# Transformer block with forget-gated attention, pooling mix and gated feed-forward

A Trainium2 kernel in Tile, and a series of changes to it. Each change is traced through the code, then its result is given.

The kernel normalises hT, projects it to gates, v, q, k and a pooling input, runs eight heads of causal attention with row maxima, adds the output projection, and ends with a second norm and a gated feed-forward. Most matmul operands are split into a float32r tile h, usually copied by ScalarE, and a remainder l, so that three matmuls stand for one product. SBUF tiles come from three main tags, u (40 slots), hs (12) and aux (3), and PSUM tiles from one tag of 8; KAT[0], allocated in a line left out, is a u tile. The code runs under tc.manual_schedule(), with small closures in fill_q, bg and later interleaved between matmul groups. Tile derives the waits from tile accesses and returns a slot once every access to its tile is done.

## The inputs

The reference program's inputs, by name, type and shape:

~~~text
x: float32 [1, 1024, 1024]
meta_tokens: float32 [16, 1024]
norm1_w: float32 [1, 1024]
w_in: float32 [1, 1024, 2056]
b_fgate: float32 [1, 8]
q_norm_w: float32 [1, 64]
k_norm_w: float32 [1, 64]
w_pool: float32 [1, 4, 128, 128]
pool_scale: float32 [1, 512]
w_out: float32 [1, 1024, 1024]
norm2_w: float32 [1, 1024]
w_gate: float32 [1, 1024, 2816]
w_up: float32 [1, 1024, 2816]
w_down: float32 [1, 2816, 1024]
~~~

## The kernel

This version passes the check below. Parts that the changes do not touch are left out, as marked.

~~~python
from contextlib import ExitStack
import concourse.bass as bass
import concourse.tile as tile
from concourse import mybir
from concourse._compat import with_exitstack
FT = mybir.dt.float32
FR = mybir.dt.float32r
AF = mybir.ActivationFunctionType
OP = mybir.AluOpType
AX = mybir.AxisListType
D = 1024
KT = D // 128
META = 16
SEQ = 1024
L = META + SEQ
NH = 8
HD = 64
NP = NH // 2
FF = 2816
NF = FF // 128
ST = 9
EPS = 1e-6
BIG = 1e30
CH3 = ((0, 348), (348, 346), (694, 346))
CHQ = ((16, 512), (528, 512))
PRE = 0
RA, LW = 10, 4
NB = (3, 6)
CW, KW, SW, W1 = 2, 2, 3, 3
TL = (2, 3)
NKEEP = 16
LL, LS = 4, 2
LA = 3
MAXN = {0: (2, 0, 0), 1: (0, 2, 2, 2, 2, 2, 2)}
SUBV = 2
MID = 1
AGE = 2
FILL = [0] * 8 + [14 / 40] * 8
@with_exitstack
def block_kernel(ctx, tc, hT, n1w, w_f, w_v, w_u, w_qk, b_f, qnw, knw, w_pool, pscale, w_out, n2w, w_g, w_up, w_d, outT):
    nc = tc.nc
    U = ctx.enter_context(tc.tile_pool(name="U", bufs=1))
    DR = ctx.enter_context(tc.tile_pool(name="DR", bufs=1, space=bass.MemoryType.DRAM))
    PSP = ctx.enter_context(tc.tile_pool(name="PSP", bufs=8, space=bass.MemoryType.PSUM))
    ctx.enter_context(tc.manual_schedule())
    NU, NHS, NAUX = 40, 12, 3
    cnt = [0]
    def nm(s):
        cnt[0] += 1
        return f"{s}_{cnt[0]}"
    def ut(cols, dt=FT, s="u"):
        return U.tile([128, cols], dt, tag="u", bufs=NU, padded_shape=None, name=nm(s))
    def hs(cols, dt=FT, s="h"):
        return U.tile([128, cols], dt, tag="hs", bufs=NHS, name=nm(s))
    def ps(s="ps"):
        return PSP.tile([128, 512], FT, tag="ps", name=nm(s))
    def const(shape, dt, s):
        return U.tile(shape, dt, name=s, bufs=1)
    def f(ap):
        return ap.bitcast(FT)
    mm = nc.tensor.matmul
    V, A, G = nc.vector, nc.scalar, nc.gpsimd
    def table(i):
        A.add_instruction(mybir.InstLoadActFuncSet(name=nc.get_next_instruction_name(), engine=mybir.EngineType.Activation,
                                                   act_func_set_id=i, ins=[], outs=[]))
    onesf = const([128, 128], FT, "onesf")
    G.memset(onesf, 1.0)
    identf = hs(128, FT, "identf")
    G.affine_select(identf, onesf, pattern=[[1, 128]], compare_op=OP.is_equal, fill=0.0, base=0, channel_multiplier=-1)
    ident = const([128, 128], FR, "ident")
    V.tensor_copy(ident, identf)
    ones = const([128, 128], FR, "ones")
    V.tensor_copy(ones, onesf)
    tri = const([128, 128], FT, "tri")
    G.affine_select(tri, onesf, pattern=[[1, 128]], compare_op=OP.is_ge, fill=0.0, base=0, channel_multiplier=-1)
    bones = const([128, 128], FR, "bones")
    G.memset(f(bones), 0.0)
    for i in range(2):
        V.tensor_copy(bones[64 * i:64 * i + 64, 64 * i:64 * i + 64], onesf[64 * i:64 * i + 64, 0:64])
    maskA = const([128, 128], FR, "maskA")
    maskf = hs(128, FT, "maskf")
    G.memset(maskf, 0.0)
# ... lines 83 to 87 left out
    sel = const([16, 8], FT, "sel")
    V.tensor_copy(sel, onesf[:16, :8])
    G.affine_select(sel, sel, pattern=[[1, 8]], compare_op=OP.is_equal, fill=0.0, base=0, channel_multiplier=-1)
    sel2 = hs(8, FT, "sel2")
    G.affine_select(sel2[:16], onesf[:16, :8], pattern=[[1, 8]], compare_op=OP.is_equal, fill=0.0, base=8, channel_multiplier=-1)
    V.tensor_add(sel, sel, sel2[:16])
    n1 = const([128, KT], FT, "n1")
# ... lines 95 to 98 left out
    bfg = const([128, NH], FT, "bfg")
    nc.sync.dma_start(n1, n1w)
    def split_w(stage, cols, mk, he, le):
        h, l = mk(cols, FR, "wh"), mk(cols, FR, "wl")
        if he is A:
            A.activation(h, stage, AF.Copy)
        else:
            he.tensor_copy(h, stage)
        le.tensor_tensor(l, stage, f(h), op=OP.subtract)
        return h, l
    def load(src, cols, mk, eng=None):
        t = mk(cols, FT, "wst")
        (eng or nc.sync).dma_start(t, src)
        return t
    def aux(cols, dt=FT, s="ax"):
        return U.tile([128, cols], dt, tag="aux", bufs=NAUX, name=nm(s))
    def rsqrt_newton(g, t, tmp, e1=None):
        (e1 or V).tensor_tensor(tmp, t, g, op=OP.mult)
        V.scalar_tensor_tensor(tmp, tmp, -0.5, g, op0=OP.mult, op1=OP.mult)
        V.scalar_tensor_tensor(g, tmp, 1.5, g, op0=OP.add, op1=OP.mult)
    table(6)
    xh, xl = [], []
    sqacc = None
    wfs = const([128, KT, 16], FR, "wfs")
    fg_ps = [ps("fg") for _ in CH3]
    k0_ps = [ps("k0") for _ in CH3]
    wv = []
    def prep_v(i):
        s = load(w_v[:, 2 * i:2 * i + 2, :].rearrange("p k f -> p (k f)"), 1024, aux)
        wv.append(split_w(s, 1024, ut, A, V))
    wk0s = aux(1024, FT, "wk0s")
    wk0 = w_qk[1].rearrange("p k f -> p (k f)")
    wk0h, wk0l = ut(1024, FR, "wh"), ut(1024, FR, "wl")
    def wk0_split(W):
        A.activation(wk0h[:, W], wk0s[:, W], AF.Copy)
        V.tensor_tensor(wk0l[:, W], wk0s[:, W], f(wk0h)[:, W], op=OP.subtract)
    A.dma_start(wk0s[:, :128], wk0[:, :128])
    A.dma_start(wk0s[:, 128:], wk0[:, 128:])
    wf = hs(KT * 8, FT, "wf")
    A.dma_start(wf, w_f.rearrange("p k f -> p (k f)"))
    for k in range(KT):
        xs = ut(L, FT, "xs")
        if k == 0:
            for o, n in CH3:
                nc.sync.dma_start(xs[:, o:o + n], hT[:, 0, o:o + n])
        else:
            nc.sync.dma_start(xs, hT[:, k, :])
        if k == 0:
            wk0_split(slice(0, 128))
            wf3 = wf.rearrange("p (k f) -> p k f", k=KT)
        h, l = ut(L, FR, "xh"), ut(L, FR, "xl")
        for o, n in CH3 if k == 0 else [(0, L)]:
            A.activation(h[:, o:o + n], xs[:, o:o + n], AF.Copy, scale=n1[:, k:k + 1])
            V.scalar_tensor_tensor(l[:, o:o + n], xs[:, o:o + n], n1[:, k:k + 1], f(h)[:, o:o + n], op0=OP.mult, op1=OP.subtract)
            if k == 0 and o == 0:
                V.tensor_copy(wfs[:, :, 0:8], wf3)
                V.tensor_tensor(wfs[:, :, 8:16], wf3, f(wfs)[:, :, 0:8], op=OP.subtract)
        xh.append(h)
        xl.append(l)
        if k == 0:
            wk0_split(slice(128, 1024))
            sqacc = ut(L, FT, "sqacc")
            A.activation(sqacc, xs, AF.Square)
        else:
            sq = ut(L, FT, "sq")
            A.activation(sq, xs, AF.Square)
            G.tensor_tensor(sqacc, sqacc, sq, op=OP.add)
        s0, s1 = k == 0, k == KT - 1
        W = slice(128 * k, 128 * k + 128)
        for c, (o, n) in enumerate(CH3):
            mm(k0_ps[c][:, :n], wk0h[:, W], h[:, o:o + n], start=s0, stop=False)
            mm(k0_ps[c][:, :n], wk0l[:, W], h[:, o:o + n], start=False, stop=False)
            mm(fg_ps[c][:16, :n], wfs[:, k, :], h[:, o:o + n], start=s0, stop=False)
        for c, (o, n) in enumerate(CH3):
            mm(k0_ps[c][:, :n], wk0h[:, W], l[:, o:o + n], start=False, stop=s1)
            mm(fg_ps[c][:16, :n], wfs[:, k, :], l[:, o:o + n], start=False, stop=s1)
        if k == 3:
            for t, src in ((n2, n2w), (psc, pscale), (bfg, bass.AP(tensor=b_f.tensor, offset=b_f.offset, ap=[[0, 128], [1, NH]]))):
                A.dma_start(t, src)
            for t, src in ((qw, qnw), (kw, knw)):
                for i in range(2):
                    A.dma_start(t[64 * i:64 * i + 64], src)
        if k >= 4:
            prep_v(k - 4)
    V.tensor_scalar(kw, kw, 8.0, None, op0=OP.mult)
    fgT = ut(L, FT, "fgT")
    for c, (o, n) in enumerate(CH3):
        A.activation(fgT[:16, o:o + n], fg_ps[c][:16, :n], AF.Copy)
    v32 = [ut(1024, FT, "v32") for _ in range(5)]
    rcol = const([128, ST], FT, "rcol")
    def v_mm(j):
        sz = min(128, L - 128 * j)
        T = slice(128 * j, 128 * j + sz)
        p = ps("v")
        for k in range(KT):
            vh, vl = wv[k // 2]
            W = slice(512 * (k % 2), 512 * (k % 2) + 512)
            mm(p[:sz], xh[k][:, T], vh[:, W], start=k == 0, stop=False)
            mm(p[:sz], xh[k][:, T], vl[:, W], start=False, stop=False)
            mm(p[:sz], xl[k][:, T], vh[:, W], start=False, stop=k == KT - 1)
        return p
    def v_evac(j, p):
        sz = min(128, L - 128 * j)
        A.activation(v32[j // 2][:sz, 512 * (j % 2):512 * (j % 2) + 512], p[:sz], AF.Copy, scale=rcol[:sz, j:j + 1])
    vp = v_mm(0)
    acch, accl = split_w(sqacc, L, ut, A, V)
    rb = ut(L, FT, "rb")
    qrow = ut(L, FT, "qrow")
# ... lines 207 to 217 left out
    A.activation(rcol, qcol, AF.Ln)
    A.activation(rcol, rcol, AF.Exp, scale=-0.5)
    rsqrt_newton(rcol, qcol, rtmp)
    for c, (o, n) in enumerate(CH3):
        p = ps()
        mm(p[:, :n], ones, acch[:, o:o + n], start=True, stop=False)
        mm(p[:, :n], ones, accl[:, o:o + n], start=False, stop=True)
        V.tensor_scalar(qrow[:, o:o + n], p[:, :n], 1.0 / D, EPS, op0=OP.mult, op1=OP.add)
    q32, k32 = [None] * NP, [None] * NP
    later = []
    def qk_evac(p, n, cols, w, out):
        h, l, s = hs(n, FR, "sqh"), hs(n, FR, "sql"), hs(n, FT, "sq")
        A.activation(h, p[:, :n], AF.Square)
        A.activation(s, p[:, :n], AF.Square)
        V.tensor_tensor(l, s, f(h), op=OP.subtract)
        def rest():
            p2 = ps("ss")
            mm(p2[:, :n], bones, h, start=True, stop=False)
            mm(p2[:, :n], bones, l, start=False, stop=True)
            t, g, s2 = hs(n, FT, "t"), hs(n, FT, "g"), hs(n, FT, "s2")
            V.scalar_tensor_tensor(t, qrow[:, cols], 64.0 * EPS, p2[:, :n], op0=OP.mult, op1=OP.add)
            A.activation(g, t, AF.Ln)
            A.activation(g, g, AF.Exp, scale=-0.5)
            G.tensor_tensor(s2, t, g, op=OP.mult)
            def last():
                V.scalar_tensor_tensor(s2, s2, -0.5, g, op0=OP.mult, op1=OP.mult)
                V.scalar_tensor_tensor(g, s2, 1.5, g, op0=OP.add, op1=OP.mult)
                V.scalar_tensor_tensor(out, p[:, :n], w, g, op0=OP.mult, op1=OP.mult)
            later.append(last)
        later.append(rest)
    def run_later(now):
        for g in now:
            g()
# ... lines 251 to 258 left out
    KAT = []
    def gates():
# ... lines 261 to 300 left out
        for j in range(ST):
# ... lines 302 to 304 left out
            o = 128 * (j % 4)
            nc.tensor.transpose(pk.bitcast(FR)[:32, o:o + sz], kaf[:sz, 32 * j:32 * j + 32], ident[:sz, :sz])
            if j % 4 == 3 or j == ST - 1:
                A.activation(KAT[0][:32, 512 * (j // 4):512 * (j // 4) + o + sz], pk[:32, :o + sz], AF.Copy)
        yield
    order = [("q", 0)] + [(c, i) for i in range(1, NP - 1) for c in "kq"]
    order += [("u", g) for g in (3, 2, 1, 0)] + [("k", NP - 1), ("q", NP - 1)]
    staged = []
    def load_w(x):
        c, i = order[x]
        return load((w_u[i] if c == "u" else w_qk[2 * i + (c == "k")]).rearrange("p k f -> p (k f)"), 1024, aux)
    gt = gates()
    for j in range(2, ST):
# ... lines 318 to 322 left out
        if j == 2:
            A.activation(rb, qrow, AF.Ln)
            A.activation(rb, rb, AF.Exp, scale=-0.5)
            rtm = ut(L, FT, "rtm")
            rsqrt_newton(rb, qrow, rtm)
        if j == 6:
            staged.append(load_w(0))
        if j == 7:
            staged.append(load_w(1))
            wcur = split_w(staged.pop(0), 1024, ut, A, V)
    def proj_mm(w, o, n):
        wh, wl = w
        p = ps("pj")
        for k in range(KT):
            W = slice(128 * k, 128 * k + 128)
            mm(p[:, :n], wh[:, W], xh[k][:, o:o + n], start=k == 0, stop=False)
            mm(p[:, :n], wl[:, W], xh[k][:, o:o + n], start=False, stop=False)
            mm(p[:, :n], wh[:, W], xl[k][:, o:o + n], start=False, stop=k == KT - 1)
        return p
    pooled, late_u, psplit = [None] * 4, [], {}
    def pool(g, u):
        src = u
        for i in range(g + 1):
            w = 1 << i
            lo = 2 * w - 1
            dst = ut(L, FT, "uw")
            G.tensor_tensor(dst[:, lo:], src[:, lo:], src[:, lo - w:L - w], op=OP.add)
            src = dst
        pooled[g] = u[:, META:]
        def last():
            V.scalar_tensor_tensor(pooled[g], src[:, META:], 1.0 / (2 << g), pooled[g], op0=OP.mult, op1=OP.subtract)
        late_u.append(last)
    v_evac(ST - 1, vp)
    for x, (c, i) in enumerate(order):
        if x + 2 < len(order):
            staged.append(load_w(x + 2))
        if c == "u":
            t = ut(L, FT, "u")
        else:
            t = ut(L if c == "k" else SEQ, FT, c + "32")
            (k32 if c == "k" else q32)[i] = t
        if x + 1 == len(order):
            now, later[:] = later[:], []
            run_later(now)
            wps = aux(512, FT, "wps")
            nc.sync.dma_start(wps, w_pool.rearrange("p g f -> p (g f)"))
            pb = [ps("pj") for _ in CHQ]
            for k in range(KT):
                W = slice(128 * k, 128 * k + 128)
                for p, (o, n) in zip(pb, CHQ):
                    mm(p[:, :n], wcur[0][:, W], xh[k][:, o:o + n], start=k == 0, stop=False)
                    mm(p[:, :n], wcur[1][:, W], xh[k][:, o:o + n], start=False, stop=False)
                    mm(p[:, :n], wcur[0][:, W], xl[k][:, o:o + n], start=False, stop=k == KT - 1)
                if k % 2:
                    g = 3 - k // 2
                    psplit[g] = split_w(pooled[g], SEQ, ut, A, V)
                if k == 2:
                    now, later[:] = later[:], []
                    run_later(now)
                if k == 4:
                    wph, wpl = split_w(wps, 512, aux, A, V)
            for p, (o, n) in zip(pb, CHQ):
                qk_evac(p, n, slice(o, o + n), qw, t[:, o - META:o - META + n])
            break
        for o, n in CHQ if c == "q" else CH3:
            p = proj_mm(wcur, o, n)
            if o < 512 and n + o < 600 and x + 1 < len(order):
                wnext = split_w(staged.pop(0), 1024, ut, A, V)
            now, later[:] = later[:], []
            if o > 512 and late_u:
                late_u.pop(0)()
            if c == "u":
                V.tensor_tensor(t[:, o:o + n], p[:, :n], rb[:, o:o + n], op=OP.mult)
            else:
                a = o - META if c == "q" else o
                qk_evac(p, n, slice(o, o + n), kw if c == "k" else qw, t[:, a:a + n])
            run_later(now)
        if c == "u":
            pool(i, t)
        wcur = wnext
    mixp = [None] * 4
    def pool_map(g):
        ph, pl = psplit[g]
        h, l = ut(SEQ, FR, "mph"), ut(SEQ, FR, "mpl")
        W = slice(128 * g, 128 * g + 128)
        for b in range(2):
            S = slice(512 * b, 512 * b + 512)
            p = ps("pm")
            mm(p, wph[:, W], ph[:, S], start=True, stop=False)
            mm(p, wpl[:, W], ph[:, S], start=False, stop=False)
            mm(p, wph[:, W], pl[:, S], start=False, stop=True)
            A.activation(h[:, S], p, AF.Copy, scale=psc[:, g:g + 1])
            V.scalar_tensor_tensor(l[:, S], p, psc[:, g:g + 1], f(h)[:, S], op0=OP.mult, op1=OP.subtract)
        mixp[g] = (h, l)
    h2 = [None] * KT
    mixa = []
    def out_mm(mix, w, half):
        p = ps("o")
        S = slice(512 * half, 512 * half + 512)
        n = len(mix)
        for k in reversed(range(n)):
            h, l = mix[k]
            W = slice(128 * k, 128 * k + 128)
            mm(p, w[0][:, W], h[:, S], start=k == n - 1, stop=False)
            mm(p, w[1][:, W], h[:, S], start=False, stop=False)
            mm(p, w[0][:, W], l[:, S], start=False, stop=k == 0)
        return p
    fill_q = []
    split_done = []
    jobs = []
    def out_load(x):
        mix_of, ks, m, first = jobs[x]
        n = 128 * sum(k1 - k0 for k0, k1 in ks)
        s, o = (hs if n <= 512 else aux)(n, FT, "wos"), 0
        for k0, k1 in ks:
            nc.sync.dma_start(s[:, o:o + 128 * (k1 - k0)], w_out[m, :, k0:k1, :].rearrange("p k f -> p (k f)"))
            o += 128 * (k1 - k0)
        return s
    def h_load(x):
        if x < len(jobs) and jobs[x][3] and h2[jobs[x][2]] is None:
            h2[jobs[x][2]] = ut(SEQ, FT, "h2")
            nc.sync.dma_start(h2[jobs[x][2]], hT[:, jobs[x][2], META:])
    def out_split(s):
        n = s.shape[1]
        if n > 512:
            return split_w(s, n, aux, A, G)
        t = aux(2 * n, FR, "wo")
        h, l = t[:, :n], t[:, n:]
        A.activation(h, s, AF.Copy)
        G.tensor_tensor(l, s, f(h), op=OP.subtract)
        return h, l
    wo = {}
    def fill(n):
        while n and fill_q and fill_q[0][0] <= len(split_done):
            fill_q.pop(0)[1]()
            n -= 1
    def out_job(x, b, p=None):
        mix_of, ks, m, first = jobs[x]
        if b == 0:
            if x not in wo:
                wo[x] = out_split(out_load(x))
            for y in (x + 1, x + 2):
                if y < len(jobs) and y not in wo:
                    wo[y] = out_load(y)
            h_load(x)
            h_load(x + 1)
        p = out_mm(mix_of(), wo[x], b) if p is None else p
        S = slice(512 * b, 512 * b + 512)
        V.tensor_tensor(h2[m][:, S], p, h2[m][:, S], op=OP.add)
        if b == 1:
            wo.pop(x)
        elif x + 1 < len(jobs):
            wo[x + 1] = out_split(wo[x + 1])
    def out_fill(need, mix_of, ks, ms, first):
        for m in ms:
            x = len(jobs)
            jobs.append((mix_of, ks, m, first))
            fill_q.extend([(need, lambda x=x: out_job(x, 0)), (need, lambda x=x: out_job(x, 1))])
    vhb = []
    for i in range(2):
        vhb.append([ut(192 * nj, FR, "vh").rearrange("p (j c) -> p j c", c=192) for nj in (5, 4)])
        for t, nj in zip(vhb[i], (5, 4)):
            V.tensor_copy(t[:, :, 64:128], onesf[:, None, 0:64].to_broadcast([128, nj, 64]))
    Mc = [const([128, 4, 68], FR, f"Mc{i}") for i in range(2)]
    for t in Mc:
        G.memset(f(t), 0.0)
        V.tensor_copy(t[:, :, 64:66], onesf[:, 0:8].rearrange("p (a e) -> p a e", e=2))
    heads = {}
    SE = V
    def stack(h):
        q, k = q32[h // 2], k32[h // 2]
        dma = nc.sync.dma_start
        T, B = slice(0, 64), slice(64, 128)
        R, O = (T, B) if h % 2 == 0 else (B, T)
        t = []
        def start():
            t.extend([ut(SEQ, FR, "Q1"), ut(SEQ, FR, "Q2"), ut(L, FR, "K1"), ut(L, FR, "K2")])
            dma(f(t[1])[64:66], f(KAT[0])[4 * h + 2:4 * h + 4, :SEQ])
            dma(f(t[3])[64:68], f(KAT[0])[4 * h:4 * h + 4])
        def kc(o, n):
            C = slice(o, o + n)
            A.activation(t[2][R, C], k[R, C], AF.Copy)
            dma(f(t[3])[T, C], f(t[2])[R, C])
            if h % 2:
                dma(f(t[2])[T, C], f(t[2])[B, C])
        def qc(o, n):
            C = slice(o, o + n)
            A.activation(t[0][R, C], q[R, C], AF.Copy)
            dma(f(t[0])[O, C], f(t[0])[R, C])
        def ql(o, n):
            C = slice(o, o + n)
            SE.tensor_tensor(t[1][T, C], q[R, C], f(t[0])[R, C], op=OP.subtract)
        def kl(o, n):
            C = slice(o, o + n)
            SE.tensor_tensor(t[2][B, C], k[R, C], f(t[2])[R, C], op=OP.subtract)
            if o:
                heads[h] = tuple(t)
        bg.extend([start, lambda: kc(0, 520), lambda: kc(520, 520), lambda: qc(0, 512), lambda: qc(512, 512),
                   lambda: ql(0, 512), lambda: kl(0, 520), lambda: ql(512, 512), lambda: kl(520, 520)])
    def vsplit(h):
        for j, a, e in ((0, 0, 2), (2, 0, 2), (4, 0, 1), (5, 1, 2), (6, 0, 2), (8, 0, 1)):
            def piece(j=j, a=a, e=e):
                sz = min(128, L - 128 * j)
                src = v32[j // 2].rearrange("p (a c) -> p a c", c=512)[:sz, a:e, 64 * h:64 * h + 64]
                t, J = vhb[h % 2][j // 5], slice(j % 5, j % 5 + e - a)
                A.activation(t[:sz, J, 0:64], src, AF.Copy)
                G.tensor_tensor(t[:sz, J, 128:192], src, f(t)[:sz, J, 0:64], op=OP.subtract)
            bg.append(piece)
    bg = []
    def background(n):
        while n and bg:
            bg.pop(0)()
            n -= 1
    mparts = {}
    def mx_steps(h, b):
        Q1, Q2, K1, K2 = heads[h]
        mp = U.tile([128, 4, 3], FT, tag="mp", bufs=3, name=nm("mp"))
# ... lines 540 to 542 left out
        for a in range(4):
            i = 4 * b + a
            T = slice(128 * i, 128 * i + 128)
            Ls = META + 128 * (i + 1)
            nch = -(-Ls // 512)
            sizes = {1: [Ls], 2: [Ls // 2] * 2, 3: [348, 346, 346]}[nch]
            o = 0
            for c, n in enumerate(sizes):
                def step(T=T, o=o, n=n, a=a, c=c, last=c == nch - 1):
                    p = ps("s")
                    mm(p[:, :n], Q1[:, T], K1[:, o:o + n], start=True, stop=False)
                    mm(p[:, :n], Q2[0:66, T], K2[0:66, o:o + n], start=False, stop=True)
                    if last:
                        V.tensor_tensor_reduce(p[:, :n], p[:, :n], maskB[:, 512 - n:], 1.0, -3e38, OP.add, OP.max,
                                               accum_out=mp[:, a, c:c + 1])
                    else:
                        V.tensor_reduce(mp[:, a, c:c + 1], p[:, :n], op=OP.max, axis=AX.X)
                steps.append(step)
                o += n
        return steps
    mcount = [0]
    def mt(h, b):
# ... lines 565 to 567 left out
        mx = U.tile([128, 4], FT, tag="mx", bufs=3, name=nm("mx"))
        V.tensor_reduce(mx, mparts[h, b], op=OP.max, axis=AX.X)
        V.tensor_scalar(mc[:, :, 66:67], mx[:, :, None], -1.0, None, op0=OP.mult)
        V.scalar_tensor_tensor(mc[:, :, 67:68], mx[:, :, None], -1.0, f(mc)[:, :, 66:67], op0=OP.mult, op1=OP.subtract)
        def fin():
            p = ps("mt")
            for a in range(4):
                nc.tensor.transpose(p.bitcast(FR)[:68, 128 * a:128 * a + 128], mc[:, a, :], ident)
            A.activation(Q2[64:68, 512 * b:512 * b + 512], p[64:68], AF.Copy)
        return fin
    a32 = {}
    def sp_steps(h, b):
        Q1, Q2, K1, K2 = heads[h]
        vb = vhb[h % 2]
        last_j = 4 if b == 0 else ST - 1
        state = {}
        def cols_of(j):
            lo = 128 * j - META - 512 * b
            return lo, max(lo, 0)
        def front(js, g):
            p = ps("st")
            p32, ph = ut(512, FT, "p32"), hs(512, FR, "ph")
            g["p32"], g["ph"], g["parts"] = p32, ph, []
            o = 0
            for j in js:
                sz = min(128, L - 128 * j)
                lo, c0 = cols_of(j)
                n = 512 - c0
                T, F = slice(128 * j, 128 * j + sz), slice(512 * b + c0, 512 * b + 512)
                x0 = c0 - lo
                nx = min(n, 128 - x0)
                mm(p[:sz, o:o + n], K1[:, T], Q1[:, F], start=True, stop=False)
                if nx > 0:
                    mm(p[:sz, o:o + nx], ident[:sz, :sz], maskA[:sz, x0:x0 + nx], start=False, stop=False)
                mm(p[:sz, o:o + n], K2[:68, T], Q2[:68, F], start=False, stop=True)
                if g["parts"] and g["parts"][-1][0] == sz:
                    g["parts"][-1][2] = o + n
                else:
                    g["parts"].append([sz, o, o + n])
                o += n
            for sz, o0, o1 in g["parts"]:
                A.activation(ph[:sz, o0:o1], p[:sz, o0:o1], AF.Exp)
                A.activation(p32[:sz, o0:o1], p[:sz, o0:o1], AF.Exp)
        def mid(g, sub):
            ph, pl, p32 = g["ph"], hs(512, FR, "pl"), g["p32"]
            g["P"] = ph, pl
            for sz, o0, o1 in g["parts"]:
                sub.tensor_tensor(pl[:sz, o0:o1], p32[:sz, o0:o1], f(ph)[:sz, o0:o1], op=OP.subtract)
        def back(js, g):
            if js[0] == 0:
                state["pv"] = ps("pv")
            pv = state["pv"]
            ph, pl = g["P"]
            o = 0
            for j in js:
                sz = min(128, L - 128 * j)
                lo, c0 = cols_of(j)
                n = 512 - c0
                v = vb[j // 5][:sz, j % 5]
                mm(pv[:, c0:], v[:, 0:128], ph[:sz, o:o + n], start=j == 0, stop=False)
                mm(pv[:64, c0:], v[:, 128:192], ph[:sz, o:o + n], start=False, stop=False)
                mm(pv[:, c0:], v[:, 0:128], pl[:sz, o:o + n], start=False, stop=j == last_j)
                o += n
        N, Dn = slice(0, 64), slice(64, 128)
        def end_a():
            pv = state["pv"]
            r = state["r"] = ut(512, FT, "r")
            A.activation(r[Dn], pv[Dn], AF.Ln)
            A.activation(r[Dn], r[Dn], AF.Exp, scale=-1.0)
        def end_b():
            pv, r = state["pv"], state["r"]
            if h % 2 == 0 and b == 0:
                a32[h // 2] = ut(SEQ, FT, "a32")
            V.tensor_tensor(pv[Dn], pv[Dn], r[Dn], op=OP.mult)
            V.scalar_tensor_tensor(r[N], pv[Dn], 2.0, r[Dn], op0=OP.subtract, op1=OP.mult)
            E = slice(64 * (h % 2), 64 * (h % 2) + 64)
            V.scalar_tensor_tensor(a32[h // 2][E, 512 * b:512 * b + 512], pv[N], -1.0, r[N], op0=OP.mult, op1=OP.mult)
            if h % 2:
                if b == 0:
                    mixa.append((ut(SEQ, FR, "mh"), ut(SEQ, FR, "ml")))
                mh, ml = mixa[h // 2]
                S = slice(512 * b, 512 * b + 512)
                def piece():
                    A.activation(mh[:, S], a32[h // 2][:, S], AF.Copy)
                    (V if h == NH - 1 else G).tensor_tensor(ml[:, S], a32[h // 2][:, S], f(mh)[:, S], op=OP.subtract)
                bg.extend([piece] + [lambda: None] * 6 + [lambda: split_done.append(h)])
        groups = ((0,), (1,), (2, 3, 4)) if b == 0 else ((0,), (1,), (2,), (3,), (4,), (5,), (6, 7, 8))
        out = []
        for x, js in enumerate(groups):
            g = {}
            out.append((lambda js=js, g=g: front(js, g), lambda sub, g=g: mid(g, sub), lambda js=js, g=g: back(js, g),
                        (end_a, end_b) if x == len(groups) - 1 else None))
        return out
    units = [(h, b) for h in range(NH) for b in range(2)]
    out_fill(0, lambda: mixp, ((4, 8),), range(0, 8), True)
    wo0 = out_load(0)
    out_fill(4, lambda: mixa[0:2], ((0, 2),), range(0, 8), False)
    wo[0] = out_split(wo0)
    h_load(0)
    wo[1] = out_load(1)
    for g in (3, 2, 1, 0):
        pool_map(g)
    stack(0)
    for x in range(2):
        fill(1)
        background(3)
        now, later[:] = later[:], []
        run_later(now)
    background(4)
    vsplit(0)
    for _ in range(7):
        fill(1)
        background(2)
    stack(1)
    for s in mx_steps(*units[0]):
        s()
        background(2)
# ... lines 685 to 689 left out
    def wc_prep(i):
        s = hs(512, FT, "wos")
        nc.sync.dma_start(s.rearrange("p (m c) -> p m c", m=2), w_out[2 * i:2 * i + 2, :, 2:4, :].rearrange("m p k f -> p m (k f)"))
        t = ut(1024, FR, "wc")
        A.activation(t[:, :512], s, AF.Copy)
        G.tensor_tensor(t[:, 512:], s, f(t)[:, :512], op=OP.subtract)
        for m in range(2):
            wc.append((t[:, 256 * m:256 * m + 256], t[:, 512 + 256 * m:768 + 256 * m]))
    def c_job(m, b):
        p = out_mm(mixa[2:4], wc[m], b)
        S = slice(512 * b, 512 * b + 512)
        V.tensor_tensor(h2[m][:, S], p, h2[m][:, S], op=OP.add)
        sq = hs(512, FT, "sq2")
        A.activation(sq, h2[m][:, S], AF.Square)
        if m == 0:
            acc[b] = sq
        else:
            G.tensor_tensor(acc[b], acc[b], sq, op=OP.add)
    def spill(ms, b):
        for m in ms:
            nc.sync.dma_start(h2d[m][:, 512 * b:512 * b + 512], h2[m][:, 512 * b:512 * b + 512])
    h2d = [DR.tile([128, SEQ], FT, name=f"h2d{m}") for m in range(KT)]
    r2 = [None, None]
    comb = {}
    def norm2(b):
        st = {}
        def n_a():
            st["a"] = split_w(acc[b], 512, hs, A, V)
        def n_b():
            ah, al = st["a"]
            p, st["t"] = ps("n2"), hs(512, FT, "t2")
            mm(p, ones, ah, start=True, stop=False)
            mm(p, ones, al, start=False, stop=True)
            V.tensor_scalar(st["t"], p, 1.0 / D, EPS, op0=OP.mult, op1=OP.add)
        def n_c():
            r2[b] = hs(512, FT, "r2")
            A.activation(r2[b], st["t"], AF.Ln)
            A.activation(r2[b], r2[b], AF.Exp, scale=-0.5)
        def n_d():
            rsqrt_newton(r2[b], st["t"], hs(512, FT, "tm2"))
        return [n_a, n_b, n_c, n_d]
    def x_half(k, b):
        S = slice(512 * b, 512 * b + 512)
        V.scalar_tensor_tensor(h2[k][:, S], h2[k][:, S], n2[:, k:k + 1], r2[b], op0=OP.mult, op1=OP.mult)
    def x_split(name, k, src, e):
        c = ut(1024, FR, "cb")
        comb.setdefault(name, [None] * 4)[k] = c
        A.activation(c[:, :512], src, AF.Copy)
        dl.append((name, lambda: e.tensor_tensor(c[:, 512:], src, f(c)[:, :512], op=OP.subtract)))
    def x_pieces(b):
        def one(k):
            if k < KT:
                x_half(k, b)
            if k:
                x_split(f"B{k // 5 + 1}{b + 1}", (k - 1) % 4, h2[k - 1][:, 512 * b:512 * b + 512], SE2[k - 1])
        return [(("X", b, k - 1), lambda k=k: one(k)) for k in range(KT + 1)]
    pq, dl = [], []
    def work(n):
        while n and (pq or dl):
            now, dl[:] = dl[:], []
            if pq:
                pq.pop(0)[1]()
            for _, g in now:
                g()
            n -= 1
    def need(tag, name):
        while tag and any(t == tag for t, _ in pq):
            work(1)
        for x in [x for x in dl if x[0] == name]:
            x[1]()
            dl.remove(x)
    def norm_pieces(b, n):
        g = norm2(b)
        pq.append((None, g[0]))
        pq.extend([(None, lambda: None)] * n + [(None, x) for x in g[1:]])
    for m in range(KT):
        fill_q.extend([(7, lambda m=m: c_job(m, 0)), (7, lambda: work(1))])
    def first_half():
        spill(range(KT), 0)
        norm_pieces(0, NB[0])
        pq.extend(x_pieces(0))
# ... lines 771 to 774 left out
    def max_next(k):
        while k:
            if not mq:
                if not ahead or ahead[0][0] not in heads:
                    return
                u = ahead.pop(0)
                mq.extend((u, x) for x in mx_steps(*u))
            u, x = mq.pop(0)
            x()
            if not mq:
                fins.append((u, mt(*u), step))
            k -= 1
# ... lines 787 to 790 left out
    def finish(age):
        while fins and fins[0][2] <= step - age:
            u, g, _ = fins.pop(0)
            g()
            ready.add(u)
    behind, mids, ends = [], [], []
    def drain(to):
        while len(behind) > to:
            g, e = behind.pop(0)
            for m in mids:
                m(V)
            mids.clear()
            g()
            if e:
                e[0]()
                ends.append(e[1])
    hidd = [DR.tile([128, SEQ], FT, name=f"hidd{i}") for i in range(NF)]
    NPR = NF // 2
    SEQ7 = (1, 2, 6, 7, 5, 3, 4)
    BOF = {1: "B11", 2: "B21", 3: "B22", 4: "T4", 5: "T1", 6: "T2", 7: "T3"}
# ... lines 811 to 818 left out
    DROP = range(NKEEP, NF - TL[0])
# ... lines 820 to 841 left out
    def w_raw(i, u):
        src = (w_up if u else w_g)[i].rearrange("p a k f -> p (a k f)")
        d = ws[i, u] = {"raw": [load(src[:, 1024 * a:1024 * a + 1024], 1024, ut) for a in range(2)], "s": {}}
        r = d["raw"]
        d["A"] = {11: r[0][:, :512], 12: r[0][:, 512:], 21: r[1][:, :512], 22: r[1][:, 512:]}
    w0 = {}
    def w0_load():
        for u in range(2):
            w_raw(0, u)
    def w0_prep(u, n):
        t = w0[u, n] = ut(1024, FR, "w0")
        src = ws[0, u]["A"][n]
        A.activation(t[:, :512], src, AF.Copy)
        dl.append((("w0", n), lambda: W0E[n].tensor_tensor(t[:, 512:], src, f(t)[:, :512], op=OP.subtract)))
    def w_prep(x):
        i, u, j = stream[x]
        d = ws[i, u]
        B = d["A"]
        E = WE[x % len(WE)]
# ... lines 861 to 872 left out
    def product(x):
        i, u, j = stream[x]
        w, p = ws[i, u]["s"].pop(j), ps("gu")
        for k in range(4):
            W, Wl = slice(128 * k, 128 * k + 128), slice(512 + 128 * k, 640 + 128 * k)
            c = comb[BOF[j]][k]
            mm(p, w[:, W], c[:, :512], start=k == 0, stop=False)
            mm(p, w[:, Wl], c[:, :512], start=False, stop=False)
            mm(p, w[:, W], c[:, 512:], start=False, stop=k == 3)
        return p
    def block(i, u, a, b, t, p=None):
        if u == 0:
            t = hs(512, FT, "eg") if t is None else t
            A.activation(t, t if p is None else p, AF.Silu)
            gate[i, a, b] = t
            return
        g = gate.pop((i, a, b))
        t = g if t is None else t
        (UE if p is None else V).tensor_tensor(t, t if p is None else p, g, op=OP.mult)
        waiting.append((2 * i + a, b, t))
    def stores():
        for ft, b, t in waiting:
            A.dma_start(hidd[ft][:, 512 * b:512 * b + 512], t)
        waiting.clear()
    def evac(x, p):
        i, u, j = stream[x]
        d = ws[i, u]
        def tt(out, other):
            V.tensor_tensor(out, p, other, op=OP.add)
# ... lines 902 to 931 left out
    def w_ahead(x):
        while raws and first[raws[0]] <= x + RA:
            w_raw(*raws.pop(0))
        while done_prep[0] < len(stream) and done_prep[0] <= x + LW:
            w_prep(done_prep[0])
            done_prep[0] += 1
# ... lines 938 to 941 left out
        def one(k):
            if k < 4:
                a, c = h2[k], h2[k + 4]
                V.tensor_tensor(a[:, lo], a[:, hi], a[:, lo], op=OP.subtract)
                T2s.append(hs(512, FT, "T2"))
                V.tensor_tensor(T2s[k], c[:, hi], a[:, lo], op=OP.subtract)
            if k:
                a, c = h2[k - 1], h2[k + 3]
                x_split("T2", k - 1, T2s[k - 1], V)
                G.tensor_tensor(a[:, hi], c[:, hi], a[:, hi], op=OP.subtract)
                G.tensor_tensor(c[:, lo], c[:, lo], T2s[k - 1], op=OP.subtract)
# ... lines 953 to 1034 left out
    for x, e in enumerate(stream):
# ... lines 1036 to 1040 left out
        late.clear()
        if len(waiting) > 1 or x > len(stream) - 3:
            stores()
        evac(x, p)
# ... lines 1045 to 1048 left out
    for r in range(2):
        order, tl = plan[r]
        pb = {(m, b): ps("d") for m in range(4) for b in range(2)}
        def part(fs, m, b):
            S = slice(512 * b, 512 * b + 512)
            for ft in fs:
                (h, l), w = hid[ft], wd[r, ft]
                W, Wl = slice(128 * m, 128 * m + 128), slice(512 + 128 * m, 640 + 128 * m)
                s0, s1 = ft == order[0], ft == order[-1]
                mm(pb[m, b], w[:, W], h[:, S], start=s0, stop=False)
                mm(pb[m, b], w[:, Wl], h[:, S], start=False, stop=False)
                mm(pb[m, b], w[:, W], l[:, S], start=False, stop=s1)
        def leave(ft):
            wd.pop((r, ft))
            if r or ft in DROP:
                hid.pop(ft)
# ... lines 1065 to 1085 left out
def kernel(**inputs):
# ... lines 1087 to 1090 left out
    def cols(w, n):
        return w.reshape(-1, 128, n, 128).transpose(2, 1, 0, 3)
    def pairs(w):
        return w.reshape(2, 4, 128, NF // 2, 2, 128).transpose(3, 2, 4, 0, 1, 5).reshape(NF // 2, 128, 4, 4, 128)
# ... lines 1095 to 1118 left out
    for name, x in arrays.items():
        x = np.ascontiguousarray(x)
        feed[f"in_{name}"] = x
        args.append(nc.dram_tensor(f"in_{name}", x.shape, mybir.dt.from_np(x.dtype), kind="ExternalInput").ap())
    args.append(nc.dram_tensor("outT", (KT, 128, SEQ), FT, kind="ExternalOutput").ap())
# ... lines 1124 to 1129 left out
~~~

## The check

Each version is built for the chip and then run in the instruction-level simulator with its race detector on. The run must end, and the outputs must be finite and agree with the reference within bounds. A version can fail by a data race (a PSUM bank conflict among them), a semaphore race, a deadlock, NaN or inf, wrong values, a read of memory that it has not written, or a refusal by the build. The simulator fills memory that was never written with NaN and refuses most reads of bytes that still belong to an earlier tile. Tile gives a tile its slot at its first write; tiles of one tag take their slots in the order in which the code first writes them, while other ready work may be reordered; a deadlock over slots is found when the kernel is built.

## Change 1, to the kernel above

~~~diff
--- before.py
+++ after.py
@@ -24,6 +24,7 @@
 CH3 = ((0, 348), (348, 346), (694, 346))
 CHQ = ((16, 512), (528, 512))
 PRE = 0
+VC, VK = 768, 6
 RA, LW = 10, 4
 NB = (3, 6)
 CW, KW, SW, W1 = 2, 2, 3, 3
@@ -125,7 +126,12 @@
     wv = []
     def prep_v(i):
         s = load(w_v[:, 2 * i:2 * i + 2, :].rearrange("p k f -> p (k f)"), 1024, aux)
-        wv.append(split_w(s, 1024, ut, A, V))
+        h, l = ut(1024, FR, "wh"), ut(1024, FR, "wl")
+        A.activation(h[:, :VC], s[:, :VC], AF.Copy)
+        if VC < 1024:
+            V.tensor_copy(h[:, VC:], s[:, VC:])
+        V.tensor_tensor(l, s, f(h), op=OP.subtract)
+        wv.append((h, l))
     wk0s = aux(1024, FT, "wk0s")
     wk0 = w_qk[1].rearrange("p k f -> p (k f)")
     wk0h, wk0l = ut(1024, FR, "wh"), ut(1024, FR, "wl")
@@ -178,9 +184,11 @@
             for t, src in ((qw, qnw), (kw, knw)):
                 for i in range(2):
                     A.dma_start(t[64 * i:64 * i + 64], src)
-        if k >= 4:
-            prep_v(k - 4)
+        if k >= VK:
+            prep_v(k - VK)
     V.tensor_scalar(kw, kw, 8.0, None, op0=OP.mult)
+    for i in range(KT - VK, 4):
+        prep_v(i)
     fgT = ut(L, FT, "fgT")
     for c, (o, n) in enumerate(CH3):
         A.activation(fgT[:16, o:o + n], fg_ps[c][:16, :n], AF.Copy)
~~~

The change splits prep_v's copy into h between A and V at column VC, and moves two of the four prep_v calls from the k loop to just after it. Two things are to be checked: whether l's subtraction reads h only after both engines have written their columns, and whether wv holds four pairs, with aux and u slots free for them, before v_mm(0) needs them.

prep_v writes `h[:, :VC]`, columns 0 to 767, with A.activation and `h[:, VC:]`, columns 768 to 1023, with V.tensor_copy. `V.tensor_tensor(l, s, f(h), op=OP.subtract)` reads all 1024 columns of the same tile through a bitcast. Tile records both writes as producers, so the subtraction waits for A's part and for V's own. Each column of h is written once and then read.

With VK = 6 the loop calls prep_v(0) at k == 6 and prep_v(1) at k == 7, and `range(KT - VK, 4)` adds 2 and 3. wv therefore holds pairs 0 to 3 in order when v_mm(0) indexes `wv[k // 2]`.

The loop's u tiles are 8 xs, 16 h and l, sqacc, 7 sq, wk0h and wk0l: 34, or 38 with two pairs. The last two pairs make 42 against 40 slots, and early xs tiles have only A and V reads issued long before. aux serves wk0s and four s from 3 slots; wk0_split at k == 0 and pair 0's subtraction return two. No release depends on a later tile.

Verdict: it passes the check.

Result: the version passed the check.

## Change 2, on top of change 1

~~~diff
--- before.py
+++ after.py
@@ -44,7 +44,7 @@
     DR = ctx.enter_context(tc.tile_pool(name="DR", bufs=1, space=bass.MemoryType.DRAM))
     PSP = ctx.enter_context(tc.tile_pool(name="PSP", bufs=8, space=bass.MemoryType.PSUM))
     ctx.enter_context(tc.manual_schedule())
-    NU, NHS, NAUX = 40, 12, 3
+    NU, NHS, NAUX = 38, 16, 3
     cnt = [0]
     def nm(s):
         cnt[0] += 1
@@ -491,6 +491,8 @@
         vhb.append([ut(192 * nj, FR, "vh").rearrange("p (j c) -> p j c", c=192) for nj in (5, 4)])
         for t, nj in zip(vhb[i], (5, 4)):
             V.tensor_copy(t[:, :, 64:128], onesf[:, None, 0:64].to_broadcast([128, nj, 64]))
+    vd = ut(1024, FT, "vd").rearrange("p (i j c) -> p i j c", i=2, j=4)
+    V.tensor_copy(vd[:, :, :, 64:128], onesf[:, None, 0:64].to_broadcast([128, 8, 64]).rearrange("p (i j) c -> p i j c", i=2))
     Mc = [const([128, 4, 68], FR, f"Mc{i}") for i in range(2)]
     for t in Mc:
         G.memset(f(t), 0.0)
~~~

The change sets NU to 38 and NHS to 16, and allocates a u tile vd whose ones columns are written and which nothing shown reads. Two things are to be checked: whether 38 u slots cover every stretch of the kernel, so that each first write finds a released slot, and whether vd's slot returns to the u tag after its only write.

When stack(1) opens, these u tiles still have readers: k32 and q32 8, v32 5, the vhb tiles 4, KAT[0] 1, mixp 8, head 0's Q1, Q2, K1, K2 4. Nine fill(1) calls have reached out_job(4, 0), which loads h2[5], so h2 adds 6. That is 36 of 38. start's DMAs first write Q2 and K2, filling 38. Then `A.activation(t[2][R, C], k[R, C], AF.Copy)` in kc needs a slot for K1.

No holder can leave. q32[0] and k32[0] wait for this stack's later pieces, head 0's four for sp_steps, whose front writes p32 behind K1 in the tag. Other q32 and k32, v32, vhb and KAT[0] wait for later heads, and h2 for later sums. mixp waits for job 7, whose weights out_split copies on A after kc's copy; the Trainium skill's PSUM page calls ScalarE's queue strict FIFO.

vd is a name new in this diff, with one access, its V.tensor_copy. Its slot does return, so the 38 are full without it, and K1 never starts.

Verdict: it deadlocks.

Result: the version deadlocked.

~~~text
DeadlockException: Deadlock detected!
Tile K1_389_2239 (needed by I-2243, InstActivation from kernel.py::514) is waiting for a slot of tag 'u' of pool 'U' (bufs=38); all of that tag's slots are held by K1_355_2037, K2_356_2038, K2_390_2240, Q1_353_2035, Q2_354_2036, Q2_388_2238, h2_331_1954, h2_350_2016, h2_367_2095, h2_372_2138, h2_377_2177, h2_382_2212, k32_140_865, k32_188_1099, k32_277_1710, k32_73_440, kat_110_642, mph_333_1958, mph_337_1972, mph_341_1986, mph_345_2000, mpl_334_1959, mpl_338_1973, mpl_342_1987, mpl_346_2001, q32_124_777, q32_168_1004, q32_216_1238, q32_300_1832, v32_59_362, v32_60_363, v32_61_364, v32_62_365, [cut]
If the tiles on a line above must be live at the same time, raise bufs= for their tag or give some of them another tag.
  line 1134, in kernel: with tile.TileContext(nc) as tc:
~~~

## Change 3, to the kernel above

~~~diff
--- before.py
+++ after.py
@@ -663,16 +663,19 @@
     wo0 = out_load(0)
     out_fill(4, lambda: mixa[0:2], ((0, 2),), range(0, 8), False)
     wo[0] = out_split(wo0)
-    h_load(0)
     wo[1] = out_load(1)
-    for g in (3, 2, 1, 0):
+    for g in (3, 2):
+        pool_map(g)
+    now, later[:] = later[:], []
+    run_later(now)
+    for g in (1, 0):
         pool_map(g)
     stack(0)
     for x in range(2):
         fill(1)
         background(3)
-        now, later[:] = later[:], []
-        run_later(now)
+        run_later(later)
+        later.clear()
     background(4)
     vsplit(0)
     for _ in range(7):
~~~

The change drops the early h_load(0), runs the pending later callbacks between the pool_map calls, and makes the following loop iterate over later itself before clearing it. Two things are to be checked: whether every rest and last closure runs exactly once, before stack(0)'s pieces read q32 and k32, and whether h2[0] gets its u slot and its load before out_job(0, 0) adds into it.

At the last entry of order, the two swaps of later, at its start and at k == 2, clear the closures of earlier chunks. The two qk_evac calls then append two rest closures, both for q32[3]. The new swap between the pool_map calls runs them, and each appends one last. At x == 0 `run_later(later)` iterates over those two; last issues only V operations and appends nothing, so the list does not grow, and later.clear() empties it before x == 1. Each closure runs once. stack(0)'s pieces read q32[0] and k32[0], whose last closures ran inside the projection loop.

The first fill(1) calls out_job(0, 0), where h_load(0) finds h2[0] None and job 0 marked first. It takes a tile and issues the DMA before out_mm and the V add, which Tile holds for the load. The u tiles then held are k32 4, q32 3 (q32[3] is first written by the two last closures, after this fill), v32 5, KAT[0], vhb 4 and mixp 8: 25, so h2[0] and h2[1] are the 26th and 27th. Nine fills still end with h2[0] to h2[5], and stack(1) reaches 40.

Verdict: it passes the check.

Result: the version passed the check.

## Change 4, on top of change 1

~~~diff
--- before.py
+++ after.py
@@ -33,8 +33,9 @@
 LL, LS = 4, 2
 LA = 3
 MAXN = {0: (2, 0, 0), 1: (0, 2, 2, 2, 2, 2, 2)}
-SUBV = 2
+SUBV = 4
 MID = 1
+ND, DIRECT = 2, (0, 1, 2, 3)
 AGE = 2
 FILL = [0] * 8 + [14 / 40] * 8
 @with_exitstack
@@ -44,7 +45,7 @@
     DR = ctx.enter_context(tc.tile_pool(name="DR", bufs=1, space=bass.MemoryType.DRAM))
     PSP = ctx.enter_context(tc.tile_pool(name="PSP", bufs=8, space=bass.MemoryType.PSUM))
     ctx.enter_context(tc.manual_schedule())
-    NU, NHS, NAUX = 40, 12, 3
+    NU, NHS, NAUX = 38, 16, 3
     cnt = [0]
     def nm(s):
         cnt[0] += 1
~~~

The change sets SUBV to 4, adds the constants ND and DIRECT, and resizes the tags to 38 u slots and 16 hs slots. Two things are to be checked: whether 38 u slots are enough for all u tiles live together at every first write, and whether the code that reads SUBV still has mid write pl, on a valid engine, before back reads it.

At stack(1) the u tiles still to be read are k32 and q32 8, v32 5, vhb 4, KAT[0] 1, mixp 8 and head 0's stack 4. The nine fill(1) calls before it end in out_job(4, 0), and its h_load(5) makes six h2 tiles. Together they hold 36 of 38. start's two DMAs give Q2 and K2 slots 37 and 38, and kc(0, 520) then writes K1 by A.activation with no slot left.

The wait closes on itself. k32[0] and q32[0] are read by this stack's remaining pieces, and Q2 and K2 by head 1's scores, which need K1. Head 0's four tiles wait for sp_steps, whose p32 is a later u write. The other q32, k32, v32, vhb and KAT[0] serve later heads, and h2 later sums. mixp's last reader, job 7, needs weights that out_split copies on A, behind kc's copy in a queue the Trainium skill's PSUM page calls strict FIFO.

mid takes its engine as sub, and drain calls `m(V)` before back's `g()`, so pl is written before its read there. ND and DIRECT are new, unused names. The build stops at K1.

Verdict: it deadlocks.

Result: the version deadlocked.

~~~text
DeadlockException: Deadlock detected!
Tile K1_388_2237 (needed by I-2241, InstActivation from kernel.py::513) is waiting for a slot of tag 'u' of pool 'U' (bufs=38); all of that tag's slots are held by K1_354_2035, K2_355_2036, K2_389_2238, Q1_352_2033, Q2_353_2034, Q2_387_2236, h2_330_1952, h2_349_2014, h2_366_2093, h2_371_2136, h2_376_2175, h2_381_2210, k32_140_865, k32_188_1099, k32_277_1710, k32_73_440, kat_110_642, mph_332_1956, mph_336_1970, mph_340_1984, mph_344_1998, mpl_333_1957, mpl_337_1971, mpl_341_1985, mpl_345_1999, q32_124_777, q32_168_1004, q32_216_1238, q32_300_1832, v32_59_362, v32_60_363, v32_61_364, v32_62_365, [cut]
If the tiles on a line above must be live at the same time, raise bufs= for their tag or give some of them another tag.
  line 1133, in kernel: with tile.TileContext(nc) as tc:
~~~

## Change 5, on top of change 3

~~~diff
--- before.py
+++ after.py
@@ -25,7 +25,7 @@
 CHQ = ((16, 512), (528, 512))
 PRE = 0
 RA, LW = 10, 4
-NB = (3, 6)
+NB = (5, 6)
 CW, KW, SW, W1 = 2, 2, 3, 3
 TL = (2, 3)
 NKEEP = 16
@@ -364,8 +364,6 @@
         if x + 1 == len(order):
             now, later[:] = later[:], []
             run_later(now)
-            wps = aux(512, FT, "wps")
-            nc.sync.dma_start(wps, w_pool.rearrange("p g f -> p (g f)"))
             pb = [ps("pj") for _ in CHQ]
             for k in range(KT):
                 W = slice(128 * k, 128 * k + 128)
@@ -379,8 +377,6 @@
                 if k == 2:
                     now, later[:] = later[:], []
                     run_later(now)
-                if k == 4:
-                    wph, wpl = split_w(wps, 512, aux, A, V)
             for p, (o, n) in zip(pb, CHQ):
                 qk_evac(p, n, slice(o, o + n), qw, t[:, o - META:o - META + n])
             break
@@ -400,6 +396,9 @@
         if c == "u":
             pool(i, t)
         wcur = wnext
+    wps = aux(512, FT, "wps")
+    nc.sync.dma_start(wps, w_pool.rearrange("p g f -> p (g f)"))
+    wph, wpl = split_w(wps, 512, aux, A, V)
     mixp = [None] * 4
     def pool_map(g):
         ph, pl = psplit[g]
@@ -420,12 +419,11 @@
         p = ps("o")
         S = slice(512 * half, 512 * half + 512)
         n = len(mix)
-        for k in reversed(range(n)):
-            h, l = mix[k]
+        for k, (h, l) in enumerate(mix):
             W = slice(128 * k, 128 * k + 128)
-            mm(p, w[0][:, W], h[:, S], start=k == n - 1, stop=False)
+            mm(p, w[0][:, W], h[:, S], start=k == 0, stop=False)
             mm(p, w[1][:, W], h[:, S], start=False, stop=False)
-            mm(p, w[0][:, W], l[:, S], start=False, stop=k == 0)
+            mm(p, w[0][:, W], l[:, S], start=False, stop=k == n - 1)
         return p
     fill_q = []
     split_done = []
@@ -437,11 +435,10 @@
         for k0, k1 in ks:
             nc.sync.dma_start(s[:, o:o + 128 * (k1 - k0)], w_out[m, :, k0:k1, :].rearrange("p k f -> p (k f)"))
             o += 128 * (k1 - k0)
+        if first:
+            h2[m] = ut(SEQ, FT, "h2")
+            nc.sync.dma_start(h2[m], hT[:, m, META:])
         return s
-    def h_load(x):
-        if x < len(jobs) and jobs[x][3] and h2[jobs[x][2]] is None:
-            h2[jobs[x][2]] = ut(SEQ, FT, "h2")
-            nc.sync.dma_start(h2[jobs[x][2]], hT[:, jobs[x][2], META:])
     def out_split(s):
         n = s.shape[1]
         if n > 512:
@@ -461,18 +458,15 @@
         if b == 0:
             if x not in wo:
                 wo[x] = out_split(out_load(x))
-            for y in (x + 1, x + 2):
-                if y < len(jobs) and y not in wo:
-                    wo[y] = out_load(y)
-            h_load(x)
-            h_load(x + 1)
+            if x + 1 < len(jobs) and x + 1 not in wo:
+                wo[x + 1] = out_load(x + 1)
         p = out_mm(mix_of(), wo[x], b) if p is None else p
         S = slice(512 * b, 512 * b + 512)
         V.tensor_tensor(h2[m][:, S], p, h2[m][:, S], op=OP.add)
         if b == 1:
             wo.pop(x)
-        elif x + 1 < len(jobs):
-            wo[x + 1] = out_split(wo[x + 1])
+            if x + 1 < len(jobs):
+                wo[x + 1] = out_split(wo[x + 1])
     def out_fill(need, mix_of, ks, ms, first):
         for m in ms:
             x = len(jobs)
~~~

The change moves the wps load and split after the projections, reverses out_mm's k order, loads h2[m] inside out_load, shortens out_job's lookahead, splits the next weights at b == 1, and raises NB[0]. Two things are to be checked: whether every wo[x] is split exactly once before out_mm reads it, and whether u slots suffice with h2[0] and h2[1] written before pool_map's tiles.

`wo[0] = out_split(wo0)` and `wo[1] = out_load(1)` precede the fills, so wo[0] is split and wo[1] raw. out_job(0, 0) finds both keys. out_job(0, 1) issues its matmuls, pops 0 and replaces wo[1] by its split. From then on out_job(x, 0) loads x + 1 raw and out_job(x, 1) splits it, so every wo[x] is split once before out_mm reads it. wph and wpl are assigned before pool_map runs; all staged weights are split by then, and wps, wph, wpl fit aux's 3 slots, wps's returning for wo[0]. out_mm starts at k == 0 and stops at k == n - 1.

Before pool_map u holds k32 4, q32 3 (q32[3] is not yet written), qrow, v32 5, KAT[0], psplit 8, vhb 4 and h2 2: 28. mixp's eight make 36 even with no psplit pair returned. Job x loads h2[x + 1], so nine fills, ending at out_job(4, 0), again give six h2 tiles, and stack(1) needs exactly 40. NB[0] adds two empty entries to pq between n_a and n_b and keeps their order.

Verdict: it passes the check.

Result: the version passed the check.

## Change 6, on top of change 1

This one passes the check and is taken as given; later changes start from it.

~~~diff
--- before.py
+++ after.py
@@ -25,7 +25,7 @@
 CHQ = ((16, 512), (528, 512))
 PRE = 0
 VC, VK = 768, 6
-RA, LW = 10, 4
+RA, LW = 12, 5
 NB = (3, 6)
 CW, KW, SW, W1 = 2, 2, 3, 3
 TL = (2, 3)
@@ -33,8 +33,9 @@
 LL, LS = 4, 2
 LA = 3
 MAXN = {0: (2, 0, 0), 1: (0, 2, 2, 2, 2, 2, 2)}
-SUBV = 2
+SUBV = 4
 MID = 1
+ND, DIRECT = 2, (0, 1, 2, 3)
 AGE = 2
 FILL = [0] * 8 + [14 / 40] * 8
 @with_exitstack
@@ -44,7 +45,7 @@
     DR = ctx.enter_context(tc.tile_pool(name="DR", bufs=1, space=bass.MemoryType.DRAM))
     PSP = ctx.enter_context(tc.tile_pool(name="PSP", bufs=8, space=bass.MemoryType.PSUM))
     ctx.enter_context(tc.manual_schedule())
-    NU, NHS, NAUX = 40, 12, 3
+    NU, NHS, NAUX = 41, 10, 3
     cnt = [0]
     def nm(s):
         cnt[0] += 1
@@ -491,6 +492,8 @@
         vhb.append([ut(192 * nj, FR, "vh").rearrange("p (j c) -> p j c", c=192) for nj in (5, 4)])
         for t, nj in zip(vhb[i], (5, 4)):
             V.tensor_copy(t[:, :, 64:128], onesf[:, None, 0:64].to_broadcast([128, nj, 64]))
+    vd = ut(1024, FT, "vd").rearrange("p (i j c) -> p i j c", i=2, j=4)
+    V.tensor_copy(vd[:, :, :, 64:128], onesf[:, None, 0:64].to_broadcast([128, 8, 64]).rearrange("p (i j) c -> p i j c", i=2))
     Mc = [const([128, 4, 68], FR, f"Mc{i}") for i in range(2)]
     for t in Mc:
         G.memset(f(t), 0.0)
@@ -533,6 +536,10 @@
                 sz = min(128, L - 128 * j)
                 src = v32[j // 2].rearrange("p (a c) -> p a c", c=512)[:sz, a:e, 64 * h:64 * h + 64]
                 t, J = vhb[h % 2][j // 5], slice(j % 5, j % 5 + e - a)
+                if h in DIRECT and j < ND:
+                    A.activation(vd[:, h % 2, j:j + 2, 0:64], src, AF.Copy)
+                    if j < 2:
+                        return
                 A.activation(t[:sz, J, 0:64], src, AF.Copy)
                 G.tensor_tensor(t[:sz, J, 128:192], src, f(t)[:sz, J, 0:64], op=OP.subtract)
             bg.append(piece)
@@ -592,9 +599,11 @@
         def cols_of(j):
             lo = 128 * j - META - 512 * b
             return lo, max(lo, 0)
+        def direct(js):
+            return h in DIRECT and js[-1] < ND
         def front(js, g):
             p = ps("st")
-            p32, ph = ut(512, FT, "p32"), hs(512, FR, "ph")
+            p32, ph = ut(512, FT, "p32"), None if direct(js) else hs(512, FR, "ph")
             g["p32"], g["ph"], g["parts"] = p32, ph, []
             o = 0
             for j in js:
@@ -614,9 +623,12 @@
                     g["parts"].append([sz, o, o + n])
                 o += n
             for sz, o0, o1 in g["parts"]:
-                A.activation(ph[:sz, o0:o1], p[:sz, o0:o1], AF.Exp)
+                if ph is not None:
+                    A.activation(ph[:sz, o0:o1], p[:sz, o0:o1], AF.Exp)
                 A.activation(p32[:sz, o0:o1], p[:sz, o0:o1], AF.Exp)
         def mid(g, sub):
+            if g["ph"] is None:
+                return
             ph, pl, p32 = g["ph"], hs(512, FR, "pl"), g["p32"]
             g["P"] = ph, pl
             for sz, o0, o1 in g["parts"]:
@@ -625,6 +637,11 @@
             if js[0] == 0:
                 state["pv"] = ps("pv")
             pv = state["pv"]
+            if g["ph"] is None:
+                j, = js
+                lo, c0 = cols_of(j)
+                mm(pv[:, c0:], vd[:, h % 2, j], g["p32"][:, :512 - c0], start=j == 0, stop=False)
+                return
             ph, pl = g["P"]
             o = 0
             for j in js:
~~~

## Change 7, on top of change 6

~~~diff
--- before.py
+++ after.py
@@ -25,7 +25,7 @@
 CHQ = ((16, 512), (528, 512))
 PRE = 0
 VC, VK = 768, 6
-RA, LW = 12, 5
+RA, LW = 10, 4
 NB = (3, 6)
 CW, KW, SW, W1 = 2, 2, 3, 3
 TL = (2, 3)
@@ -45,7 +45,7 @@
     DR = ctx.enter_context(tc.tile_pool(name="DR", bufs=1, space=bass.MemoryType.DRAM))
     PSP = ctx.enter_context(tc.tile_pool(name="PSP", bufs=8, space=bass.MemoryType.PSUM))
     ctx.enter_context(tc.manual_schedule())
-    NU, NHS, NAUX = 41, 10, 3
+    NU, NHS, NAUX = 40, 12, 3
     cnt = [0]
     def nm(s):
         cnt[0] += 1
~~~

The change sets RA and LW to 10 and 4, and NU and NHS to 40 and 12, leaving the direct vd path as it is. Two things are to be checked: whether back's vd matmul opens pv's accumulation over every column that later matmuls add to, and whether 40 u and 12 hs slots, with vd and p32 counted, free a slot for every first write.

For j = 0 cols_of gives lo = -16 or -528, so c0 = 0, and `mm(pv[:, c0:], vd[:, h % 2, j], ...)` has start true over all 512 columns and 128 partitions. j = 1 begins at c0 = 112 or 0, inside them, so pv is opened whole.

In u, k32 and q32 hold 8, v32 5, vhb 4, KAT[0] 1, mixp 8, head 0's stack 4 and, after nine fills, h2 6: 36. vd is read by back for heads 0 to 3, so it stays and makes 37. stack(1) first writes Q2 and K2 in start, then K1 in kc: 40. qc(0, 512) next writes Q1 with A.activation and finds no slot.

q32[0] waits for qc and ql, which need Q1; k32[0] waits for kl, issued on V behind ql. The Trainium skill's PSUM page calls both engines' queues strict FIFO. mixp waits for job 7, whose weights out_split copies on A behind qc's copy. Head 0's tiles and vd wait for sp_steps, whose p32 is a later u write, and the rest serve later heads and sums. Q1 never gets a slot.

Verdict: it deadlocks.

Result: the version deadlocked.

~~~text
DeadlockException: Deadlock detected!
Tile Q1_387_2236 (needed by I-2252, InstActivation from kernel.py::521) is waiting for a slot of tag 'u' of pool 'U' (bufs=40); all of that tag's slots are held by K1_355_2037, K1_389_2238, K2_356_2038, K2_390_2239, Q1_353_2035, Q2_354_2036, Q2_388_2237, h2_331_1954, h2_350_2016, h2_367_2095, h2_372_2137, h2_377_2176, h2_382_2211, k32_140_865, k32_188_1099, k32_277_1710, k32_73_440, kat_110_642, mph_333_1958, mph_337_1972, mph_341_1986, mph_345_2000, mpl_334_1959, mpl_338_1973, mpl_342_1987, mpl_346_2001, q32_124_777, q32_168_1004, q32_216_1238, q32_300_1832, v32_59_362, v32_60_363, v32_61_364 [cut]
If the tiles on a line above must be live at the same time, raise bufs= for their tag or give some of them another tag.
  line 1149, in kernel: with tile.TileContext(nc) as tc:
~~~
